# A change to a kernel

A Trainium2 kernel in Tile. Each change is traced through the code before it is run; then its result is given, and at the end why.

## The inputs

From the reference program:

~~~python
D_MODEL = 1024
BATCH = 1
SEQ = 2048
DEPTH = 1
DEC_BATCH = 1
DEC_SEQ = 64
PAST_LEN = 2048
CHUNK = 64
HEAD_DIM = 64
N_HEADS = 8
N_KV_HEADS = 2
GROUP = N_HEADS // N_KV_HEADS
ATTN_WIDTH = N_HEADS * HEAD_DIM
KV_WIDTH = N_KV_HEADS * HEAD_DIM
WINDOW = 128
WIN_CACHE = min(WINDOW, PAST_LEN)
ROPE_THETA = 10000.0
RET_HEADS = 4
RET_HEAD_DIM = 128
RET_WIDTH = RET_HEADS * RET_HEAD_DIM
RET_THETA = 10000.0
MIX_WIDTH = ATTN_WIDTH + RET_WIDTH
D_FF = 4 * D_MODEL
EPS = 1e-6
SPLITS = [ATTN_WIDTH,
          ATTN_WIDTH + KV_WIDTH,
          ATTN_WIDTH + 2 * KV_WIDTH,
          ATTN_WIDTH + 2 * KV_WIDTH + RET_WIDTH,
          ATTN_WIDTH + 2 * KV_WIDTH + 2 * RET_WIDTH,
          ATTN_WIDTH + 2 * KV_WIDTH + 3 * RET_WIDTH]
IN_WIDTH = ATTN_WIDTH + 2 * KV_WIDTH + 4 * RET_WIDTH
kernel_name = 'hymba_swa_sink_retention_stream_step'
_drawn_inputs = setup_inputs
def setup_inputs(seed: int = 0) -> dict:
    key = jax.random.key(seed)
    ks = jax.random.split(key, 16)
    f32 = jnp.float32
    x_prompt = jax.random.normal(ks[0], (BATCH, SEQ, D_MODEL), f32)
    x_sample = jax.random.normal(ks[1], (DEC_BATCH, DEC_SEQ, D_MODEL), f32)
    cache_k = jax.random.normal(ks[2], (DEPTH, DEC_BATCH, WIN_CACHE, N_KV_HEADS, HEAD_DIM), f32)
    cache_v = jax.random.normal(ks[3], (DEPTH, DEC_BATCH, WIN_CACHE, N_KV_HEADS, HEAD_DIM), f32)
    state_ret = jax.random.normal(ks[4], (DEPTH, DEC_BATCH, RET_HEADS, RET_HEAD_DIM, RET_HEAD_DIM), f32)
    norm1 = 1.0 + 0.05 * jax.random.normal(ks[5], (DEPTH, D_MODEL), f32)
    w_in = jax.random.normal(ks[6], (DEPTH, D_MODEL, IN_WIDTH), f32) * D_MODEL ** -0.5
    sinks = 0.5 * jax.random.normal(ks[7], (DEPTH, N_HEADS), f32)
    w_out = jax.random.normal(ks[8], (DEPTH, MIX_WIDTH, D_MODEL), f32) * MIX_WIDTH ** -0.5
    norm2 = 1.0 + 0.05 * jax.random.normal(ks[9], (DEPTH, D_MODEL), f32)
    w_up = jax.random.normal(ks[10], (DEPTH, D_MODEL, D_FF), f32) * D_MODEL ** -0.5
    w_down = jax.random.normal(ks[11], (DEPTH, D_FF, D_MODEL), f32) * D_FF ** -0.5
    norm_f = 1.0 + 0.05 * jax.random.normal(ks[12], (D_MODEL,), f32)
    return {'x_prompt': x_prompt, 'x_sample': x_sample, 'cache_k': cache_k, 'cache_v': cache_v,
            'state_ret': state_ret, 'norm1': norm1, 'w_in': w_in, 'sinks': sinks, 'w_out': w_out,
            'norm2': norm2, 'w_up': w_up, 'w_down': w_down, 'norm_f': norm_f}
def setup_inputs(seed=0):
    import zlib
    import numpy as np
    out = dict(_drawn_inputs(seed))
    spreads = {}
    factors = {'sinks': 64.0}
    for name, (base, spread) in spreads.items():
        noise = np.random.default_rng([zlib.crc32(name.encode()), seed]).standard_normal(out[name].shape)
        drawn = base * np.exp(spread * noise) if base else spread * noise
        out[name] = __import__('jax').numpy.asarray(drawn.astype(out[name].dtype))
    for name, factor in factors.items():
        out[name] = (out[name] * factor).astype(out[name].dtype)
    return out
~~~

## The kernel

This version passes the check below. Parts that the changes do not touch are left out, as marked.

~~~python
import math
from contextlib import ExitStack
import numpy as np
import concourse.bass as bass
import concourse.tile as tile
from concourse import mybir
from concourse.masks import make_identity
from concourse._compat import with_exitstack
F32 = mybir.dt.float32
F32R = mybir.dt.float32r
AF = mybir.ActivationFunctionType
ALU = mybir.AluOpType
AX = mybir.AxisListType
PS = bass.MemoryType.PSUM
DR = bass.MemoryType.DRAM
D = 1024
FF = 4096
SEQ = 2048
DEC = 64
NTOK = SEQ + DEC
NT = SEQ // 128 + 1
EPS = 1e-6
CN = (384, 512, 512)
C0 = (0, 384, 896)
WP = sum(CN)
NB = 352
NBLK = NTOK // NB
NP = 3
PN = 2 * NB
ORDER = (1, 6, 5, 7, 2, 4, 3)
_LOG_G = np.log1p(-np.exp2(np.float32(-5.0) - np.arange(4, dtype=np.float32))).astype(np.float32)
@with_exitstack
def body(ctx, tc, xt, xd, xtok, w1, wout, wup, wdn, gains, sinks, ck, cv, sret, rot, rdec, qdec, dmask,
         yT, nkp, nvp, nrp, nks, nvs, nrs):
    nc = tc.nc
    NK = D // 128
    cp = ctx.enter_context(tc.tile_pool(name="const", bufs=1))
    dp = ctx.enter_context(tc.tile_pool(name="scratch", bufs=1, space=DR))
    late, early, order = ExitStack(), ExitStack(), ExitStack()
    mscr = dp.tile([8, 128, NTOK], F32, name="mscr")
    hscr = dp.tile([NK, 128, NTOK], F32, name="hscr")
    ascr = dp.tile([NP, 7, 128, 4, NB], F32, name="ascr")
    vscr = dp.tile([NP, 7, 128, 16, NB], F32, name="vscr")
    uscr = dp.tile([4, 128, 16, 512], F32, name="uscr")
    sscr = dp.tile([4, 4, 128, 2048], F32, name="sscr")
    idf = cp.tile([128, 128], F32, name="idf")
    make_identity(nc, idf)
    idr = cp.tile([128, 128], F32R, name="idr")
    nc.vector.tensor_copy(idr, idf)
    ones = cp.tile([128, 128], F32R, name="ones")
    nc.vector.tensor_scalar(ones, idf, 0.0, 1.0, op0=ALU.mult, op1=ALU.add)
    gsb = cp.tile([128, 3, NK], F32, name="gsb")
    sk = cp.tile([128, 2, 4], F32, name="sk")
    nsk = cp.tile([128, 2, 4], F32, name="nsk")
    mhalf = cp.tile([128, 3], F32, name="mhalf")
    nc.gpsimd.memset(mhalf, -0.5)
    ss = cp.tile([128, NT], F32, name="ss")
    rs = cp.tile([128, NT], F32, name="rs")
    hrs = cp.tile([128, NT], F32, name="hrs")
    rsv = cp.tile([128, NT, 4], F32, name="rsv")
    def pool(**kw):
        return tc.tile_pool(reuse_waits="tile", **kw)
    qp = ctx.enter_context(tc.tile_pool(name="qp", bufs=8))
    quads = [0]
    def quad(name, dt=F32R, tag=None):
        quads[0] += 1
        return qp.tile([128, 4, NB], dt, name=name, tag=tag or "qab"[1 + (quads[0] - 1) // 8 % 2])
    def split_scaled(t, x, g):
        nc.scalar.activation(t[:, 0], x, AF.Copy, scale=g)
        nc.vector.scalar_tensor_tensor(t[:, 1], x, g, t[:, 0].bitcast(F32), op0=ALU.mult, op1=ALU.subtract)
    k1 = late.enter_context(tc.tile_pool(name="k1", bufs=1))
    wk = late.enter_context(tc.tile_pool(name="wk", bufs=1))
    wB = early.enter_context(tc.tile_pool(name="wB", bufs=8, side="right"))
    xp = early.enter_context(tc.tile_pool(name="xp", bufs=2, side="right"))
    zp = ctx.enter_context(tc.tile_pool(name="zp", bufs=3, space=PS))
    pp = ctx.enter_context(tc.tile_pool(name="pp", bufs=5, space=PS))
    tabs = {}
    last_pool = [None]
    def load_tables(ph):
        h = slice(2 * ph, 2 * ph + 2)
        eng = nc.gpsimd if ph else nc.sync
        qd = k1.tile([128, 2, 128], F32, name="qd")
        dm = k1.tile([128, 2, 128], F32, name="dm")
        dms = k1.tile([64, 2, 64], F32, name="dms")
        eng.dma_start(qd, qdec[:, h])
        eng.dma_start(dm, dmask[:, h])
        eng.dma_start(dms, dmask[0:64, 4 + 2 * ph:6 + 2 * ph, 0:64])
        tabs[ph] = qd, dm, dms
    rd = k1.tile([128, 2, 4], F32, name="rd")
    def load_w(ph, c, k, spare=False, tag=None):
        n = CN[c]
        x = qp.tile([128, 4, NB], F32, name="wraw", tag="b").rearrange("p a n -> p (a n)") if spare else \
            wk.tile([128, 2, 384 if tag == "p" else 256], F32, name="waraw", tag=tag).rearrange("p a n -> p (a n)") if tag else \
            xp.tile([128, 512], F32, name="raw", bufs=6)
        nc.sync.dma_start(x[:, :n], w1[ph, :, k, C0[c]:C0[c] + n])
        return x[:, :n]
    def weights(ph, c, raws=(), ks=range(NK)):
        out = []
        n = CN[c]
        for k in ks:
            x = raws[k]
            s = wB.tile([128, 2, n], F32R, name=f"w1_{ph}_{c}_{k}", tag="c0") if c == 0 else \
                quad(f"w1_{ph}_{c}_{k}", tag="qab"[c]).rearrange("p a n -> p (a n)")[:, :1024].rearrange("p (a n) -> p a n", a=2)
            split_scaled(s, x, gsb[:, 0, k:k + 1])
            out.append(s)
        return out
    def tok(t):
        return t * 128, (128 if t < NT - 1 else DEC)
    def load_x(t, first=False, tag="xr"):
        t0, T = tok(t)
        xr = xp.tile([128, NK, 128], F32, name="xr", tag=tag, bufs=1)
        if T < 128:
            xr = xr.rearrange("p k t -> p (k t)")[:, :NK * T].rearrange("p (k t) -> p k t", k=NK)
        if not first:
            nc.sync.dma_start(xr, xt[:, :, t0:t0 + T] if T == 128 else xd)
        return xr
    def split_x(t, xr, first=False):
        t0, T = tok(t)
        xh = xp.tile([128, NK, 128], F32R, name="xh")
        xl = xp.tile([128, NK, 128], F32R, name="xl") if T == 128 else None
        for a in (slice(0, 4), slice(4, 8)) if first else (slice(0, 8),):
            h = xh[:, a, :T]
            l = xl[:, a, :] if T == 128 else xh[:, a, 64:128]
            nc.scalar.activation(h, xr[:, a, :T], AF.Copy)
            (nc.vector if first else nc.gpsimd).tensor_sub(l, xr[:, a, :T], h.bitcast(F32))
        return xh, xl
    def load_aux(ph, t, tag="xk"):
        t0, T = tok(t)
        rt = xp.tile([128, 384], F32, name="rt")
        if ph == 0:
            xk = xp.tile([128, D], F32, name="xk", tag=tag, bufs=1)
            nc.sync.dma_start(xk[:T], xtok[t0:t0 + T])
            squares[t] = xk
        nc.sync.dma_start(rt[:T], rot[t0:t0 + T])
        return rt
    squares = {}
    last_act, last_dve = [None], [None]
    def token_norm(t):
        t0, T = tok(t)
        xk = squares.pop(t)
        with tc.issue_after(last_act[0].ins) if last_act[0] is not None else ExitStack():
            nc.scalar.activation(xk[:T], xk[:T], AF.Square, accum_out=ss[:T, t:t + 1])
            ms = means[t] = xp.tile([128, 1], F32, name="ms")
            nc.gpsimd.tensor_scalar(ms[:T], ss[:T, t:t + 1], 1.0 / D, EPS, op0=ALU.mult, op1=ALU.add)
            nc.gpsimd.tensor_tensor(rs[:T, t:t + 1], ms[:T], mhalf[:T, 0:1], op=ALU.pow)
    means = {}
    def token_rest(t):
        t0, T = tok(t)
        ms = means.pop(t)
        nc.gpsimd.tensor_scalar(hrs[:T, t:t + 1], rs[:T, t:t + 1], 0.5, None, op0=ALU.mult)
        nc.gpsimd.tensor_scalar(ss[:T, t:t + 1], ms[:T], 4.0 / 128, None, op0=ALU.mult)
        nc.gpsimd.tensor_scalar(rsv[:T, t, :], rd[:T, 0 if T == 128 else 1, :], rs[:T, t:t + 1], None, op0=ALU.mult)
    def xprep(n):
        if n not in xraw:
            xraw[n] = load_x(tiles[n][1])
        return list(split_x(tiles[n][1], xraw[n]))
    def psum(name, dt=F32):
        return pp.tile([128, 512], dt, name=name, tag="w")
    def rotate(dst, z, T, t, nb, hd, cs):
        h = hd // 2
        r = rs[:T, t:t + 1]
        t1 = wk.tile([128, 512], F32, name="rot1", tag="rot1", bufs=2)[:T, :nb * hd].rearrange(
            "p (b d) -> p b d", d=hd)
        t2 = wk.tile([128, 512], F32, name="rot2", tag="rot2", bufs=2)[:T, :nb * hd].rearrange(
            "p (b d) -> p b d", d=hd)
        c, s = cs[:, 0], cs[:, 1]
        def bc(a, w):
            return a.unsqueeze(1).broadcast_to([T, nb, w])
# ... lines 169 to 172 left out
    def new_kw():
        return wk.tile([128, 2, 256], F32R, name="kw", bufs=2)
    def new_hl():
        return wk.tile([128, 128], F32R, name="hl", bufs=3)
    def keys(xs):
        for x, o in xs:
            for d in (o[0:64, 0], o[64:128, 1]):
                nc.scalar.activation(d, x, AF.Copy)
        yield
        for x, o in xs:
            for d in (o[0:64, 1], o[64:128, 0]):
                nc.vector.tensor_sub(d, x, o[0:64, 0].bitcast(F32))
        yield
    class Att:
        pass
    def att_a(c, ph, t, z0, rt, kw, kw_next, hl_prev):
        t0, T = tok(t)
        c.ph, c.t, c.t0, c.T, c.kw, c.kw_next, c.hl_prev, c.nch = ph, t, t0, T, kw, kw_next, hl_prev, T // 64
        zr = c.zr = wk.tile([128, 6, 64], F32, name="zr", bufs=2)
# ... lines 192 to 196 left out
        vd = c.vd = wk.tile([128, 2, 128], F32R, name="vd", bufs=3)
# ... lines 198 to 212 left out
    def att_b(c):
# ... lines 214 to 224 left out
        qT = c.qT = wk.tile([128, 2, 4, 64], F32R, name="qT")
        xs, parts = [], []
        for h in range(2):
            a, b = slice(64 * h, 64 * h + 64), slice(64 - 64 * h, 128 - 64 * h)
            xs.append(pq[a, 0:256].rearrange("p (j c q) -> p j c q", j=2, q=64)[:, :, :nch])
            parts.append([qT[r, :nch, h::2].rearrange("p c j q -> p j c q") for r in (a, b)])
            nc.scalar.activation(parts[h][0], xs[h], AF.Copy)
        next(k)
        for x, (qh, ql) in zip(xs, parts):
            nc.vector.tensor_sub(ql, x, qh.bitcast(F32))
        if c.kw_next is not None:
            nc.vector.tensor_copy(c.kw_next[:, :, 0:128], c.kw[:, :, 128:256].bitcast(F32))
    def att_c(a):
        t, g, kw, qT, nch = a.t, a.ph, a.kw, a.qT, a.nch
        p = a.p = wk.tile([128, 2, 384], F32, name="p")
        mx = wk.tile([128, 4], F32, name="mx")
        ngm = wk.tile([128, 4], F32, name="ngm")
        sm = wk.tile([128, 4], F32, name="sm")
        es = wk.tile([128, 4], F32, name="es")
# ... lines 244 to 278 left out
    def att_d(a):
# ... lines 280 to 283 left out
        K = 128 if n == 2 and t > 0 else 64
# ... lines 285 to 291 left out
        th = wk.tile([128, 512], F32R, name="ph")
        tl = wk.tile([128, 512], F32R, name="pl")
        tm = wk.tile([128, 2, 256], F32R, name="pm")
# ... lines 295 to 305 left out
    def att_e(a):
# ... lines 307 to 309 left out
        for c in range(nch):
            for i, (l, r) in enumerate(a.parts[c]):
                nc.tensor.matmul(po[:, 256 * c:256 * c + 256], l, r, start=i == 0, stop=i == len(a.parts[c]) - 1)
        ob = wk.tile([64, 512], F32, name="ob")
        nc.scalar.activation(ob[:, :nu * 128], po[64:128, :nu * 128], AF.Copy)
        mix = wk.tile([128, 2, 2, 64], F32, name="mix", bufs=2)
        def view(x, h):
            return x[:64, :nu * 128].rearrange("d (c p h q) -> d h p c q", p=2, h=2, q=64)[:, h]
# ... lines 318 to 321 left out
    def ret_a(c, ph, t, z1, rt):
        t0, T = tok(t)
        c.rt0, c.rT, c.rt_, c.h0 = t0, T, t, 2 * ph
        cs = rt[:T, 128:384].rearrange("p (a d) -> p a d", a=2)
        qk = c.qk = wk.tile([128, 4, 128], F32, name="qk", bufs=2)
        rotate(qk[:T], z1[:T].rearrange("p (b d) -> p b d", d=128), T, t, 4, 128, cs)
    def ret_v(c, z2):
        t, T, h0 = c.rt_, c.rT, c.h0
        vs = c.vs = wk.tile([128, 2, 128], F32, name="vs")
        for h in range(2):
            nc.scalar.activation(vs[:T, h], z2[:T, h * 128:h * 128 + 128], AF.Copy,
                                 scale=rsv[:T, t, h0 + h:h0 + h + 1])
        gz = z2[:T, 256:512]
        sig = wk.tile([128, 256], F32, name="sig")
        last_act[0] = nc.scalar.activation(sig[:T], gz, AF.Tanh, scale=hrs[:T, t:t + 1])
        c.sil = sig
        nc.vector.scalar_tensor_tensor(sig[:T], sig[:T], 1.0, gz, op0=ALU.add, op1=ALU.mult)
    def ret_b(c):
        T, h0, qk = c.rT, c.h0, c.qk
        pt = psum("ptr")
        for b in range(4):
            nc.tensor.transpose(pt[:, b * 128:b * 128 + T], qk[:T, b], idf[:T, :T])
        pv = pt.rearrange("p (b n) -> p b n", b=4)[:, :, :T]
        c.rqT = wk.tile([128, 2, 128], F32, name="rqT")
        c.rkT = wk.tile([128, 2, 128], F32, name="rkT")
        nc.vector.tensor_mul(c.rqT[:, :, :T], pv[:, 0:2], tabs[c.ph][0][:, :, :T])
        nc.scalar.activation(c.rkT[:, :, :T], pv[:, 2:4], AF.Copy)
    def ret_c(c):
        T, h0 = c.rT, c.h0
        pss = psum("pss")
        for h in range(2):
            nc.tensor.matmul(pss[:T, h * 128:h * 128 + T], c.rkT[:, h, :T], c.rqT[:, h, :T], start=True, stop=True)
        sd = c.sd = wk.tile([128, 2, 128], F32, name="sd")
        msk = tabs[c.ph][1 if T == 128 else 2]
        nc.vector.tensor_mul(sd[:T, :, :T], pss[:T, :256].rearrange("p (h n) -> p h n", h=2)[:, :, :T], msk)
    def ret_d(c, old):
# ... lines 358 to 367 left out
        s2 = wk.tile([128, 2], F32, name="s2")
        rr = wk.tile([128, 2], F32, name="rr")
        ro = c.ro = wk.tile([128, 2, 128], F32, name="ro")
# ... lines 371 to 375 left out
        for h in range(2):
            o = pst[:, h * 128:h * 128 + 128]
            st = wk.tile([128, 128], F32, name=f"st{h}", bufs=2)
# ... lines 379 to 382 left out
                nc.vector.scalar_tensor_tensor(st, old[h], gC, o, op0=ALU.mult, op1=ALU.add)
            new.append(st)
            if t >= NT - 2:
                nc.gpsimd.dma_start((nrp if t == NT - 2 else nrs)[h0 + h], st)
        for h in range(2):
            nc.vector.scalar_tensor_tensor(ro[:T, h], pr[:T, h * 128:h * 128 + 128], rr[:T, h:h + 1],
                                           c.sil[:T, h * 128:h * 128 + 128], op0=ALU.mult, op1=ALU.mult)
        return new
    def ret_e(c):
        T, h0, t0 = c.rT, c.h0, c.rt0
        prt = psum("prt")
        for h in range(2):
            nc.tensor.transpose(prt[:, h * 128:h * 128 + T], c.ro[:T, h], idf[:T, :T])
        mr = wk.tile([128, 2, 128], F32, name="mr")
        nc.scalar.activation(mr[:, :, :T], prt[:, :256].rearrange("p (h n) -> p h n", h=2)[:, :, :T], AF.Copy)
        nc.gpsimd.dma_start(mscr[4 + h0:6 + h0, :, t0:t0 + T].rearrange("f p n -> p f n"), mr[:, :, :T])
    def load_cache(ph):
        cf = wk.tile([128, 2, 64], F32, name="cf")
        (nc.gpsimd if ph else nc.sync).dma_start(cf[:, 0], cv[:, ph])
        (nc.gpsimd if ph else nc.sync).dma_start(cf[:, 1], ck[:, ph])
        return cf
    def cache_prep(cf):
        hl = new_hl()
        nc.scalar.activation(hl[:, 0:64], cf[:, 0], AF.Copy)
        nc.vector.tensor_sub(hl[:, 64:128], cf[:, 0], hl[:, 0:64].bitcast(F32))
        return hl
    caches = {}
    ws = {}
    st_hist = {}
    att = {}
    kws = {}
    xs = {}
    def load_states(ph):
        for h in range(2):
            st = wk.tile([128, 128], F32, name=f"sts{h}")
            nc.sync.dma_start(st, sret[2 * ph + h])
            st_hist.setdefault((ph, NT - 2, "in"), []).append(st)
    def get_states(ph, t):
        return st_hist.get((ph, t - 1, "in") if t == NT - 1 else (ph, t - 1))
    stages = dict(att_b=att_b, att_c=att_c, att_d=att_d, att_e=att_e, ret_b=ret_b, ret_c=ret_c, ret_e=ret_e)
    def do_stage(name, ph, t):
        c = att[ph, t]
        if name == "att_a":
            if (ph, t) not in kws:
                kws[ph, t] = new_kw()
            if t < NT - 2:
                kws[ph, t + 1] = new_kw()
            if t == NT - 1:
                c.cf = caches.pop(ph, None) or load_cache(ph)
            hl_prev = cache_prep(c.cf) if t == NT - 1 else (att[ph, t - 1].hl if t else None)
            att_a(c, ph, t, c.z[0], xs[ph, t][2], kws[ph, t], kws[ph, t + 1] if t < NT - 2 else None, hl_prev)
        elif name == "ret_a":
            ret_a(c, ph, t, c.z[1], xs[ph, t][2])
        elif name == "ret_v":
            ret_v(c, c.z[2])
        elif name == "ret_d":
            st_hist[ph, t] = ret_d(c, get_states(ph, t))
        else:
            stages[name](c)
    mixes = {}
    def split(h, l, x):
        nc.scalar.activation(h, x, AF.Copy)
        return nc.vector.tensor_sub(l, x, h.bitcast(F32))
    wlast = [None]
    def load_mix(p, f, raw):
        raw = raw[:, :PN]
        nc.sync.dma_start(raw, mscr[f, :, p * PN:p * PN + PN])
        t = quad("mhl").rearrange("p (a n) t -> p a (n t)", a=2)
        split(t[:, 0], t[:, 1], raw)
        mixes.setdefault(p, []).append(t)
    LAT = dict(z0=4.3, b_c=3.4, c_d=6.0, d_e=4.27, z1=3.56, rb_c=1.82, rc_d=1.63, z2_d=1.76, rd_e=5.0, z2_e=4.91, buf=2.43)
    COST = dict(att_b=0.25, att_c=0.85, att_d=0.66, att_e=0.72, ret_b=0.44, ret_c=0.44, ret_d=1.3, ret_e=0.22)
    clock = [0.0]
    done = {}
    queue = []
    def ready(name, n):
        def at(st, m, lat):
            if m < 0:
                return 0.0
            return done[st, m] + LAT[lat] * slow.get(n, 1.0) if (st, m) in done else None
        need = dict(
            att_b=[("z0", n, "z0"), ("att_c", n - 1, "buf"), ("att_e", n - (1 if tiles[n][1] == S else 2), "buf")],
            att_c=[("att_b", n, "b_c"), ("att_d", n - 1, "buf")],
            att_d=[("att_c", n, "c_d"), ("att_e", n - 1, "buf")],
            att_e=[("att_d", n, "d_e")],
            ret_b=[("z1", n, "z1"), ("ret_c", n - 1, "buf"), ("ret_d", n - 2, "buf")],
            ret_c=[("ret_b", n, "rb_c"), ("ret_d", n - 1, "buf")],
            ret_d=[("ret_c", n, "rc_d"), ("z2", n, "z2_d"), ("ret_e", n - 1, "rc_d")],
            ret_e=[("ret_d", n, "rd_e"), ("z2", n, "z2_e")])[name]
        ts = [at(*x) for x in need]
        return None if any(x is None for x in ts) else max(ts)
    def run_ready(limit):
        while True:
            best = None
            for st in queue:
                r = ready(st[0], st[1])
                if r is not None and r <= limit and (best is None or r < best[0]):
                    best = (r, st)
            if best is None:
                return
            r, st = best
            queue.remove(st)
            clock[0] = max(clock[0], r) + COST[st[0]]
            do_stage(st[0], st[2], st[3])
            done[st[0], st[1]] = clock[0]
    def group(ph, t, ci, n_):
        if ci == 0:
            att[ph, t] = Att()
            att[ph, t].z = {}
            queue.extend((st, n_, ph, t) for st in COST)
        xh, xl = xs[ph, t][:2]
        n = CN[ci]
        z = zp.tile([128, 512], F32, name="z")
        for k in range(NK):
            run_ready(clock[0])
            s = ws[ph, ci][k]
            wh, wl = s[:, 0], s[:, 1]
            nc.tensor.matmul(z[:, :n], xh[:, k], wh, start=k == 0, stop=False)
            nc.tensor.matmul(z[:, :n], xh[:, k], wl, start=False, stop=k == NK - 1 and xl is None)
            if xl is not None:
                nc.tensor.matmul(z[:, :n], xl[:, k], wh, start=False, stop=k == NK - 1)
            clock[0] += (2 if xl is None else 3) * n * 0.4237e-3
        if xl is None:
            zb = wk.tile([64, 512], F32, name="zb", tag="ob")
            zz = wk.tile([64, 512], F32, name="zz")
            nc.scalar.activation(zb[:, :n], z[64:128, :n], AF.Copy)
            nc.vector.tensor_add(zz[:, :n], z[0:64, :n], zb[:, :n])
            z = zz
        done[f"z{ci}", n_] = clock[0] + (0.6 if (ci, n_) == (0, 0) else 0)
        att[ph, t].z[ci] = z
        if (n_, ci) != (1, 0):
            do_stage(("att_a", "ret_a", "ret_v")[ci], ph, t)
        else:
            del done["z0", 1]
        if (n_, ci) == (0, 1):
            do_stage("att_a", *tiles[1])
            done["z0", 1] = clock[0]
    slow = {0: 2.4, 1: 2.4, **dict.fromkeys((2, 4, 15, 16, 17, 18, 20, 32), 2.0)}
    S = NT - 1
    units = [(0, u) for u in [(S, 0)] + [(t,) for t in range(1, S - 2)] + [(S - 2, S - 1)]]
    units += [(1, u) for u in [(0, 1)] + [(t,) for t in range(2, S - 1)] + [(S - 1, S)]]
    tiles = [(ph, t) for ph, u in units for t in u]
    groups = [(ph, t, ci) for ph, u in units for ci in range(3) for t in u]
    last_use = {(ph, ci): max(i for i, g in enumerate(groups) if (g[0], g[2]) == (ph, ci))
                for ph in range(2) for ci in range(3)}
    order.enter_context(tc.manual_schedule(engines={mybir.EngineType.PE, mybir.EngineType.SP}))
    idle = psum("idle")
    for _ in range(18):
        nc.tensor.matmul(idle[:, 0:128], idr, ones, start=True, stop=True)
    a, b = tiles[:2]
    xraw = {0: load_x(a[1], True)}
    def load_part(n, k):
        t0, T = tok(tiles[n][1])
        (nc.sync if n else nc.scalar).dma_start(xraw[n][:, k:k + 4, :T], xt[:, k:k + 4, t0:t0 + T] if T == 128 else xd[:, k:k + 4])
    load_part(0, 0)
    nc.scalar.dma_start(gsb, gains)
    load_part(0, 4)
    first = cp.tile([128, 3], F32, name="first")
    nc.scalar.activation(first, mhalf, AF.Copy)
    raws = [load_w(0, 0, k, True) for k in range(NK)]
    x0 = split_x(a[1], xraw[0], True)
    ws[0, 0] = weights(0, 0, raws)
    xraw[1] = load_x(b[1], True, "xk")
    for k in range(2):
        load_part(1, 4 * k)
    x1 = split_x(b[1], xraw[1], True)
    raws = [load_w(0, 1, k, True) for k in range(NK)]
    xs[a] = [*x0, load_aux(*a, "xr")]
    nc.sync.dma_start(rd, rdec)
    ws[0, 1] = weights(0, 1, raws)
    token_norm(a[1])
    raws = [load_w(0, 2, k, tag=(None, None, None, "ph", "pl", "pm", "p")[k]) for k in range(NK - 1)]
    caches[0] = load_cache(0)
    xs[b] = [*x1, load_aux(*b)]
    token_norm(b[1])
    raws.append(load_w(0, 2, NK - 1))
    load_states(0)
    nc.sync.dma_start(sk, sinks)
    nc.gpsimd.tensor_scalar(nsk, sk, -1.0, None, op0=ALU.mult)
    ws[0, 2] = weights(0, 2, raws, range(4))
    def blocks(u):
        j = slice(4 * (u % 4), 4 * (u % 4) + 4)
        return [[x[k, :, j].rearrange("p j c -> p (j c)") if u < 4 else x[k, u - 4] for k in range(4)]
                for x in ((uscr, wup) if u < 4 else (sscr, wdn))]
    COPIES = (("S1", "L21", 0), ("S3", "L11", 2), ("S2", "S1", 12), ("S4", "S2", 24))
    SUMS = (("S1", "L22", 4), ("S3", "L21", 6), ("S2", "L11", 16), ("S4", "L12", 28))
    def sum_step(u, dst, src, half):
        S, L = blocks(u)
        at = dict(zip(("S1", "S2", "S3", "S4", "L11", "L12", "L21", "L22"), S + L))
        if half is None:
            with tc.issue_after(last_pool[0].ins):
                nc.gpsimd.dma_start(at[dst], at[src], accum_op=ALU.add, max_dma_last_dim=8192)
        else:
            c = slice(half * 1024, half * 1024 + 1024)
            nc.sync.dma_start(at[dst][:, c], at[src][:, c])
    change = groups.index((0, S - 2, 0)) - 2
    where = [i for i in range(groups.index((0, 1, 2)), len(groups)) if not change <= i < change + 14]
    PIECES = {3: ((0, 0), (0, 1)), 4: ((0, 2), (0, 3)), 5: ((0, 4), (0, 5), (1, 0), (1, 1)),
              6: ((0, 6), (0, 7), (1, 2), (1, 3)), 7: ((1, 4), (1, 5), (2, 0), (2, 1)),
              8: ((1, 6), (1, 7), (2, 2), (2, 3)), 9: ((2, 4), (2, 5)), 10: ((2, 6), (2, 7))}
    RING = [(c, k) for c in range(3) for k in range(6 if c else NK)]
    ahead = {c: {} for c in range(3)}
    coming = iter(RING)
    def load_ring(n):
        for _ in range(n):
            ck = next(coming, None)
            if ck is not None:
                ahead[ck[0]][ck[1]] = load_w(1, *ck)
    def load_pair(c):
        x = xp.tile([128, 2, 512], F32, name="xk", bufs=1)
        nc.sync.dma_start(x, w1[1, :, 6:8, C0[c]:C0[c] + 512])
        ahead[c].update({6: x[:, 0], 7: x[:, 1]})
    sums = {}
    for u in range(8):
        for dst, src, g in SUMS:
            sums.setdefault(where[7 * u + g], []).append((u, dst, src, None))
        for dst, src, g in COPIES:
            for half in range(2):
                sums.setdefault(where[7 * u + g + half], []).append((u, dst, src, half))
    aux = []
    first_wo = []
    prepared = 0
    for i, (ph, t, ci) in enumerate(groups):
        n_ = tiles.index((ph, t))
        if i == 1:
            load_tables(0)
            with tc.issue_after(last_dve[0].ins):
                ws[0, 2] += weights(0, 2, raws, range(4, NK))
        if (ph, t, ci) == (1, S - 1, 0):
            load_states(1)
        for n in (n_ + 1, n_ + 2):
            if n < len(tiles) and tiles[n] not in xs and (n == n_ + 1 or ci == 2 and groups[i + 1][1] != t
                                                          and groups[i + 1][2] == 2):
                xs[tiles[n]] = xprep(n)
                aux.append((i + (groups[i + 1][:2] == (ph, t)), tiles[n]))
                prepared = i
        n = len(xs)
        if n < len(tiles) and n not in xraw and i >= (prepared + 2 if tiles[n] != (1, 1) else change + 7):
            xraw[n] = load_x(tiles[n][1])
        for u in [u for u in squares if (0, u) in tiles[:n_ + 2] and ci == 0 or (0, u) == tiles[n_]]:
            token_norm(u)
        if aux and aux[0][0] <= i:
            u = aux.pop(0)[1]
            xs[u].append(load_aux(*u))
        if i == change:
            load_ring(6)
        if i == change + 4:
            load_pair(1)
        if i == change + 6:
            n = len(xs)
            assert tiles[n] == (1, 1) and n not in xraw
            xraw[n] = load_x(1)
        group(ph, t, ci, n_)
        for x in sums.pop(i, ()):
            sum_step(*x)
        if (ph, ci) == (0, 2) and i == last_use[0, 2]:
            load_tables(1)
        todo = PIECES.get(i - change, ())
        for c, k in todo:
            ws.setdefault((1, c), []).extend(weights(1, c, ahead[c], (k,)))
        load_ring(sum(x in RING for x in todo))
        if (1, 7) in todo:
            load_pair(2)
        if i == last_use[1, 1]:
            for f in range(8):
                load_mix(0, f, wB.tile([128, 768], F32, name="mraw", tag="c0"))
            raw = xp.tile([128, 1024], F32, name="wo0raw", tag="xr", bufs=1)
            nc.sync.dma_start(raw, wout[0])
            for a in range(2):
                w = xp.tile([128, 2, 512], F32R, name="wo0", tag=("xl", "xk")[a], bufs=2 - a)
                first_wo.append((w[:, 0], w[:, 1]))
            for a in range(2):
                split(*first_wo[a], raw[:, a * 512:a * 512 + 512])
    assert not sums
    nc.sync.dma_start(nks[0:64], ck[64:128])
    nc.sync.dma_start(nvs[0:64], cv[64:128])
    early.close()
    wr = ctx.enter_context(pool(name="wr", bufs=6, side="right"))
    upper = ExitStack()
    wp = upper.enter_context(pool(name="wp", bufs=8, side="right"))
    opened = ExitStack()
    P = {}
    add, sub = nc.vector.tensor_add, nc.vector.tensor_sub
    def wslot(name):
        return wp.tile([128, 2, 512], F32R, name=name, tag="w")
    def rawslot(name):
        return wr.tile([128, 1024], F32, name=name, tag="wr")
    def arslot(name, dt=F32):
        return P["ar"].tile([128, 4, NB], dt, name=name, tag="ar")
    class Norm:
        def split(self, dst, acc, r, t):
            self.dst, self.n, self.m, self.y = dst, acc.shape[-1], t[0], t[1]
            self.h, self.l = r
            nc.vector.tensor_copy(self.h, acc)
            sub(self.l, acc, self.h.bitcast(F32))
        def sums(self):
            self.pn = []
            for c in range(0, self.n, NB):
                pn_ = psum("pn_")[:, :NB]
                nc.tensor.matmul(pn_, ones, self.h[:, c:c + NB], start=True, stop=False)
                nc.tensor.matmul(pn_, ones, self.l[:, c:c + NB], start=False, stop=True)
                self.pn.append(pn_)
        def power(self):
            m, y = self.m, self.y
            for i, pn_ in enumerate(self.pn):
                nc.vector.tensor_scalar(m[:, i * NB:i * NB + NB], pn_, 1.0 / D, EPS, op0=ALU.mult, op1=ALU.add)
            nc.scalar.activation(y, m, AF.Sqrt)
            nc.vector.reciprocal(y, y)
            nc.vector.tensor_mul(m, m, y)
            nc.vector.tensor_mul(m, m, y)
            nc.vector.tensor_scalar(m, m, -0.5, 1.5, op0=ALU.mult, op1=ALU.add)
            nc.vector.tensor_mul(self.dst, y, m)
    def right_sums(r, t):
        sub(t[:, 0:2], r[:, 0:2], r[:, 1::2])
        add(t[:, 2], r[:, 3], t[:, 0])
        sub(t[:, 3], r[:, 2], t[:, 2])
    RIGHT = {1: 0, 2: 1, 3: 2, 5: 3, 7: 4, 6: 5, 4: 6}
    LEFT = {5: 0, 6: 1, 7: 2, 3: 3}
    PLAIN = {1: 0, 2: 1, 4: 3}
    def load_wout(d):
        raw = rawslot("woraw")
        nc.sync.dma_start(raw, wout[d])
        out = []
        for i in range(2):
            s = wslot("wo")
            wlast[0] = split(s[:, 0], s[:, 1], raw[:, i * 512:i * 512 + 512])
            out.append((s[:, 0], s[:, 1]))
        return out
    def out_part(p, hooks):
        n0 = p * PN
        acc = None
        for d in range(NK):
            w = wnext.pop()
            if (p, d) != (NP - 1, NK - 1):
                wnext.append(load_wout((d + 1) % NK))
            mix = mixes[p]
            xres = P["op"].tile([128, PN], F32, name="xres", bufs=3) if P else rawslot("xres")[:, :PN]
            nc.sync.dma_start(xres, xt[:, d, n0:n0 + PN])
            for b in range(2):
                cs = slice(b * NB, b * NB + NB)
                po = zp.tile([128, 512], F32, name="y", tag="z") if d % 2 or not P else psum("y")
                for f in range(8):
                    if not P:
                        run_ready(clock[0])
                        clock[0] += 0.48
                    wh, wl = (w[f // 4][a][:, f % 4 * 128:f % 4 * 128 + 128] for a in range(2))
                    mh, ml = mix[f][:, 0, cs], mix[f][:, 1, cs]
                    nc.tensor.matmul(po[:, :NB], wh, mh, start=f == 0, stop=False)
                    nc.tensor.matmul(po[:, :NB], wh, ml, start=False, stop=False)
                    nc.tensor.matmul(po[:, :NB], wl, mh, start=False, stop=f == 7)
                with ExitStack() if P else tc.issue_after(wlast[0].ins):
                    add(xres[:, cs], po[:, :NB], xres[:, cs])
            nc.sync.dma_start(hscr[d, :, n0:n0 + PN], xres)
            sq = P["rp"].tile([128, PN], F32, name="sq", bufs=2) if P else rawslot("sq")[:, :PN]
            nc.scalar.activation(sq, xres, AF.Square)
            if acc is not None:
                nc.gpsimd.tensor_add(sq, sq, acc)
            acc = sq
            for h in hooks.get(d, ()):
                h()
        return acc
    def norm_part(p, slot):
        n = Norm()
        def split():
            r, t = (slot(*x).rearrange("p (a n) t -> p a (n t)", a=2) for x in (("nr", F32R), ("nt", F32)))
            n.split(P["rs2"][:, p * PN:p * PN + PN], accs[p], (r[:, 0], r[:, 1]), (t[:, 0], t[:, 1]))
        return split, n.sums, n.power
    def a_sums(p, slot):
        n0 = p * PN
        r, t = {}, {}
        def load(k):
            r[k] = slot("ra")
            nc.sync.dma_start(r[k].rearrange("p (i n) t -> p i (n t)", i=2),
                              hscr.rearrange("(i k) p n -> k p i n", i=2)[k, :, :, n0:n0 + PN])
        def compute(k):
            t[k] = slot("ta")
            for i in range(2):
                x = r[k][:, 2 * i:2 * i + 2].rearrange("p n t -> p (n t)")
                nc.vector.scalar_tensor_tensor(x, x, gsb[:, 1, 4 * i + k:4 * i + k + 1], P["rs2"][:, n0:n0 + PN],
                                               op0=ALU.mult, op1=ALU.mult)
            right_sums(r[k], t[k])
        def store(k):
            nc.sync.dma_start(ascr[p, 0, :, k], r[k][:, 0])
            nc.sync.dma_start(ascr[p, 1:3, :, k].rearrange("o p n -> p o n"), r[k][:, 2:4])
            nc.sync.dma_start(ascr[p, 3:7, :, k].rearrange("o p n -> p o n"), t[k])
        return load, compute, store
    def a_load(p, i):
        r = arslot("rr")
        nc.sync.dma_start(r, ascr[p, RIGHT[i]])
        return r
    def a_split(r):
        h, l = quad("ah"), quad("al")
        split(h, l, r)
        return h, l
    A, accs, wnext = {}, {}, []
    def later(f, *a):
        return lambda: f(*a)
    def opslot(name, dt=F32):
        return P["op"].tile([128, 4, NB], dt, name=name, tag="as", bufs=5)
    def next_mix(p, f):
        load_mix(p, f, rawslot("mraw"))
    def phase1_done():
        while queue:
            run_ready(1e9)
        order.close()
        late.close()
        P["ar"] = ctx.enter_context(pool(name="ar", bufs=2))
        P["rp"] = upper.enter_context(pool(name="rp", bufs=1, side="right"))
        P["op"] = opened.enter_context(pool(name="op", bufs=1, side="right"))
        P["rs2"] = P["rp"].tile([128, NTOK], F32, name="rs2")
    wnext.append(first_wo)
    hooks = {d: [later(next_mix, 1, 2 * (d - 2) + k) for k in range(2)] for d in range(2, 6)}
    hooks[2].insert(0, phase1_done)
    accs[0] = out_part(0, hooks)
    n = norm_part(0, opslot)
    steps = a_sums(0, opslot)
    hooks = {d: [] for d in range(NK)}
    for d in range(3):
        hooks[d].append(n[d])
    for k in range(4):
        hooks[2 + k] += [later(next_mix, 2, 2 * k + x) for x in range(2)]
        hooks[3 + k].append(later(steps[1], k))
    for k in range(4):
        hooks[4 + k].insert(0, later(steps[2], k))
        hooks[2 + k].append(later(steps[0], k))
    accs[1] = out_part(1, hooks)
    n = norm_part(1, opslot)
    hooks = {d: [] for d in range(NK)}
    for d in range(3):
        hooks[4 + d].append(n[d])
    rr = []
    def a_next(k):
        if k > 1:
            A[0, ORDER[k - 2]] = a_split(rr.pop(0))
        rr.append(a_load(0, ORDER[k]))
    for k in range(6):
        hooks[max(k - 1, 0)].append(later(a_next, k))
    accs[2] = out_part(2, hooks)
    a_next(6)
    for i in ORDER[5:]:
        A[0, i] = a_split(rr.pop(0))
    opened.close()
    def up_weights(j):
        src = {}
        for n, i in enumerate(ORDER):
            if n % 2 == 0:
                r = rawslot("upr")
            x = r[:, n % 2 * 512:n % 2 * 512 + 512]
            nc.sync.dma_start(x, wup[PLAIN[i], :, j] if i in PLAIN else uscr[LEFT[i], :, j])
            src[i] = x
        return src
    def up_pair(p, j, after):
        src = up_weights(j)
        a, b, c = psum("a"), psum("b"), zp.tile([128, 512], F32, name="c", tag="z")
        bank = {1: a, 2: a, 6: b, 7: b, 4: b, 5: c, 3: c}
        pc, u2, u3 = (up.tile([128, NB], F32, name=n, bufs=2) for n in ("pc", "u2", "u3"))
        C = up.tile([128, 8, NB], F32, name="C", bufs=2)
        for i in ORDER:
            w = wslot("wu")
            split(w[:, 0], w[:, 1], src[i])
            ah, al = A[p, i]
            o = bank[i][:, :NB]
            for k in range(4):
                wh, wl = (w[:, x, k * 128:k * 128 + 128] for x in range(2))
                nc.tensor.matmul(o, wh, ah[:, k], start=k == 0 and i in (1, 6, 5), stop=False, skip_group_check=True)
                nc.tensor.matmul(o, wh, al[:, k], start=False, stop=False, skip_group_check=True)
                nc.tensor.matmul(o, wl, ah[:, k], start=False, stop=k == 3 and i in (2, 4, 3), skip_group_check=True)
            if i == 1:
                nc.scalar.activation(pc, o, AF.Copy)
# ... lines 852 to 863 left out
        V = C[:, 0:4]
# ... lines 865 to 869 left out
    with pool(name="up", bufs=1, side="right") as up:
        for p in range(NP):
            def after(i):
                if j == 15 and p + 1 < NP:
                    A[p + 1, i] = a_split(a_load(p + 1, i))
            for j in range(16):
                up_pair(p, j, after)
                if p == 0 and j == 0:
                    n2 = norm_part(2, arslot)
                if p == 0 and 1 <= j <= 3:
                    n2[j - 1]()
                if p + 1 < NP:
                    if j == 4:
                        steps = a_sums(p + 1, arslot)
                    if 4 <= j < 12 and j % 2 == 0:
                        steps[0](j // 2 - 2)
                    elif 4 < j < 12:
# ... lines 887 to 892 left out
    DOWN = (1, 2, 6, 7, 4, 5, 3)
    count = [0]
    def bank():
        count[0] += 1
        return (zp.tile([128, 512], F32, name="y", tag="z") if count[0] % 8 in (1, 4, 7) else psum("y"))[:, :NB]
    def left(i, d, first=False):
        out = []
        for g in range(2):
# ... lines 901 to 903 left out
            if first:
                w = [wr.tile([128, 1024], F32R, name="wd0", tag="wr") for _ in range(2)]
            else:
                x = wd.tile([128, 2, 1024], F32R, name="wd", tag="wd")
# ... lines 908 to 911 left out
    def right(p, i, c):
        r = arslot("rv")
        nc.sync.dma_start(r, vscr[p, RIGHT[i], :, 4 * c:4 * c + 4])
        h, l = quad("vh"), quad("vl")
        split(h, l, r)
        return h, l
    def residual(p, q):
        i, n = q // 10 - 1, q % 10 - 1
        t = xp2.tile([128, 4, NB], F32, name=f"H{q}")
        n0 = p * PN + n * NB
        nc.sync.dma_start(t, hscr[4 * i:4 * i + 4, :, n0:n0 + NB].rearrange("k p n -> p k n"))
        return t
    def tmp(name, dt):
        return xp2.tile([128, NB], dt, name=name)
    def final_norm(n0, acc, ys):
        n = Norm()
        rs = tmp("ry", F32)
        def scale():
            n.power()
            for i, y in enumerate(ys):
                for k in range(4):
                    nc.vector.scalar_tensor_tensor(y[:, k], y[:, k], gsb[:, 2, 4 * i + k:4 * i + k + 1], rs,
                                                   op0=ALU.mult, op1=ALU.mult)
                nc.sync.dma_start(yT[4 * i:4 * i + 4, :, n0:n0 + NB].rearrange("k p n -> p k n"), y)
        return (lambda: n.split(rs, acc, (tmp("nah", F32R), tmp("nal", F32R)), (tmp("nm", F32), tmp("ny", F32)))), \
            n.sums, scale
    class Sum:
        def __init__(self):
            self.acc = None
        def __call__(self, y):
            if self.acc is None:
                self.acc = xp2.tile([128, NB], F32, name="acc", bufs=2)
                nc.scalar.activation(self.acc, y, AF.Square)
                return
            sq = xp2.tile([128, NB], F32, name="sq", bufs=2)
            nc.scalar.activation(sq, y, AF.Square)
            nc.gpsimd.tensor_add(self.acc, self.acc, sq)
    CUTS = ((0, 128), (128, 256), (256, NB))
    def last_norm(n0, parts, ys):
        pt = [bank() for _ in CUTS]
        for i, x in enumerate(parts):
            for j, (a, e) in enumerate(CUTS):
                nc.tensor.matmul(pt[j][:e - a, 0:2], x[:, a:e], onesf[:, 0:2], start=i == 0, stop=i == len(parts) - 1)
        m = tmp("nm", F32)
        for j, (a, e) in enumerate(CUTS):
# ... lines 957 to 971 left out
    W = {steps[0]: left(*steps[0][1:], True)}
    R = {prods[0]: [right(0, DOWN[0], c) for c in range(4)]}
    pending = {}
    for n, (p, i, d) in enumerate(steps):
        last = p == NP - 1
        if d == 0 and i == DOWN[0]:
            H = {q: residual(p, q) for q in (11, 21, 22, 12)}
            X1 = xp2.tile([128, 4, NB], F32, name="X1")
            U3 = xp2.tile([128, 4, NB], F32, name="U3")
            s1, s2 = Sum(), Sum()
        if n + 1 < len(steps):
            W[steps[n + 1]] = left(*steps[n + 1][1:])
        m = prods.index((p, i)) + 1
        if m < len(prods):
            R.setdefault(prods[m], []).append(right(*prods[m], d))
        w, v = W.pop((p, i, d)), R[p, i]
# ... lines 988 to 1016 left out
        elif i == 3 and last and d == 3:
            s2.last = xp2.tile([128, NB], F32, name="sq", bufs=2)
# ... lines 1019 to 1021 left out
        elif i == 3:
            add(h[12], o, h[12])
            s2(h[12])
        if last and i in (5, 3):
            q = 22 if i == 5 else 12
            g = 4 * (q // 10 - 1) + d
            nc.scalar.activation(h[q], h[q], AF.Copy, scale=gsb[:, 2, g:g + 1])
        if n in pending:
            pending.pop(n)()
        if d == 3 and (i == 4 or i == 3 and not last):
            steps3 = final_norm(p * PN, s1.acc, (H[11], H[21])) if i == 4 else \
                final_norm(p * PN + NB, s2.acc, (H[12], H[22]))
# ... lines 1034 to 1036 left out
_FA = np.array([
# ... lines 1038 to 1042 left out
_FR = np.array([
# ... lines 1044 to 1052 left out
def _rot_table():
    pos = np.arange(NTOK).astype(np.float32)[:, None]
    out = []
    for f in (_FA, _FR):
        ang = (pos * f[None, :]).astype(np.float32).astype(np.float64)
        c, s = np.cos(ang), np.sin(ang)
        out += [c, c, -s, s]
    return np.ascontiguousarray(np.concatenate(out, axis=1).astype(np.float32))
def _decay_tables():
    lg = _LOG_G.astype(np.float64)
    i = np.arange(128.0)
    rd = np.zeros((128, 2, 4))
    for a, C in enumerate((128, 64)):
        rd[:, a, :] = np.exp(lg[None, :] * (C - 1 - i)[:, None]) * 128.0 ** -0.5
    qd = np.broadcast_to(np.exp(lg[:, None] * (i + 1)[None, :])[None], (128, 4, 128))
    causal = (i[None, :] >= i[:, None]).astype(np.float64)
    dm = np.concatenate([causal[:, None, :] * np.exp(-lg * C)[None, :, None] for C in (128, 64)], axis=1)
    return [np.ascontiguousarray(a.astype(np.float32)) for a in (rd, qd, dm)]
_OUT_SHAPES = [(8, 128, NTOK), (128, 2, 64), (128, 2, 64), (4, 128, 128), (128, 2, 64), (128, 2, 64), (4, 128, 128)]
def _arrays(x_prompt, x_sample, cache_k, cache_v, state_ret, norm1, w_in, sinks, w_out, norm2, w_up, w_down, norm_f):
# ... lines 1073 to 1077 left out
    for ph in range(2):
# ... lines 1079 to 1084 left out
        phs.append(wp.reshape(8, 128, WP).transpose(1, 0, 2))
    w1 = f(np.stack(phs, 0))
    wup = f(np.asarray(w_up)[0].reshape(2, 4, 128, 2, 16, 128).transpose(3, 0, 2, 4, 1, 5).reshape(4, 128, 16, 512))
    wout = f(np.asarray(w_out)[0].reshape(8, 128, 8, 128).transpose(2, 1, 0, 3).reshape(8, 128, 1024))
# ... lines 1089 to 1093 left out
    rd, qd, dm = _decay_tables()
    return dict(xt=xt, xd=f(xt[:, :, SEQ:]), xtok=f(xa), w1=w1, wout=wout, wup=wup, wdn=wdn,
                gains=gains, sinks=sk, ck=f(np.asarray(cache_k)[0, 0]), cv=f(np.asarray(cache_v)[0, 0]),
                sret=f(np.asarray(state_ret)[0, 0]), rot=_rot_table(), rdec=rd, qdec=qd, dmask=dm)
def kernel(**inputs):
# ... lines 1099 to 1103 left out
    for name, a in ins.items():
        arrays[f"in_{name}"] = a
        args.append(nc.dram_tensor(f"in_{name}", a.shape, mybir.dt.from_np(a.dtype), kind="ExternalInput").ap())
    for i, shape in enumerate(_OUT_SHAPES):
        args.append(nc.dram_tensor(f"out_{i}", shape, F32, kind="ExternalOutput").ap())
    with tile.TileContext(nc, schedule_with_timeline_sim=True) as tc:
        body(tc, *args)
    r = run_bass_kernel_spmd(nc, [arrays], core_ids=[0])
    o = [np.asarray(r.results[0][f"out_{i}"]) for i in range(len(_OUT_SHAPES))]
    y = np.ascontiguousarray(o[0].reshape(D, NTOK).T)
    return (y[None, :SEQ], y[None, SEQ:], o[1][None, None], o[2][None, None], o[3][None, None],
            o[4][None, None], o[5][None, None], o[6][None, None])
~~~

## The check

Each version is built for the chip and then run in the instruction-level simulator with its race detector on. The run must end, and the outputs must be finite and agree with the reference within bounds. A version can fail by a data race, a semaphore race, a deadlock, NaN or inf, wrong values, a read of memory that it has not written, or a refusal by the build. The simulator fills memory that was never written with NaN and refuses most reads of bytes that still belong to an earlier tile. Tile gives a tile its slot at its first write; tiles of one tag take their slots in the order in which the code first writes them, while other ready work may be reordered; a deadlock over slots is found when the kernel is built. The race detector takes semaphore waits and drains, with what follows from them, as order. Queue order serves between TensorE's matmuls and transposes, except in the row-tile case below; on another engine it does not order a compute instruction's write after an earlier compute instruction's read, whatever the distance. It also counts as data races, when nothing orders them, two engines on one PSUM bank and 32-partition quadrant, reads included; two matmuls from different row tiles of one tiling mode into one bank and quadrant; and two Pool instructions in which different Q7 cores both read or both write the same 16 partitions, the cores being counted from each operand's start partition. A wait on an engine's compute instruction covers its earlier compute instructions. Most reads of SBUF or PSUM bytes last written under another tensor's name are refused, padding included.

## Change 1, to the kernel above

~~~diff
--- before.py
+++ after.py
@@ -580,18 +580,13 @@
     PIECES = {3: ((0, 0), (0, 1)), 4: ((0, 2), (0, 3)), 5: ((0, 4), (0, 5), (1, 0), (1, 1)),
               6: ((0, 6), (0, 7), (1, 2), (1, 3)), 7: ((1, 4), (1, 5), (2, 0), (2, 1)),
               8: ((1, 6), (1, 7), (2, 2), (2, 3)), 9: ((2, 4), (2, 5)), 10: ((2, 6), (2, 7))}
-    RING = [(c, k) for c in range(3) for k in range(6 if c else NK)]
     ahead = {c: {} for c in range(3)}
-    coming = iter(RING)
+    coming = iter([(c, k) for c in range(3) for k in range(NK)])
     def load_ring(n):
         for _ in range(n):
             ck = next(coming, None)
             if ck is not None:
                 ahead[ck[0]][ck[1]] = load_w(1, *ck)
-    def load_pair(c):
-        x = xp.tile([128, 2, 512], F32, name="xk", bufs=1)
-        nc.sync.dma_start(x, w1[1, :, 6:8, C0[c]:C0[c] + 512])
-        ahead[c].update({6: x[:, 0], 7: x[:, 1]})
     sums = {}
     for u in range(8):
         for dst, src, g in SUMS:
@@ -626,12 +621,8 @@
             xs[u].append(load_aux(*u))
         if i == change:
             load_ring(6)
-        if i == change + 4:
-            load_pair(1)
-        if i == change + 6:
-            n = len(xs)
-            assert tiles[n] == (1, 1) and n not in xraw
-            xraw[n] = load_x(1)
+            n = tiles.index((1, 1))
+            xraw[n] = load_x(1, tag="xk")
         group(ph, t, ci, n_)
         for x in sums.pop(i, ()):
             sum_step(*x)
@@ -640,9 +631,7 @@
         todo = PIECES.get(i - change, ())
         for c, k in todo:
             ws.setdefault((1, c), []).extend(weights(1, c, ahead[c], (k,)))
-        load_ring(sum(x in RING for x in todo))
-        if (1, 7) in todo:
-            load_pair(2)
+        load_ring(len(todo))
         if i == last_use[1, 1]:
             for f in range(8):
                 load_mix(0, f, wB.tile([128, 768], F32, name="mraw", tag="c0"))
~~~

### Trace

1. The diff, hunk by hunk.
 - Hunk 1: `RING` goes. `coming` now yields all 24 pairs (c, k), so k = 6, 7 of c = 1, 2 come through `load_w` into tag "raw" (xp, bufs=6). `load_pair`, which used tag "xk" (bufs=1, 4096 bytes per partition), goes.
 - Hunk 2: `load_pair(1)` at change + 4 and the "xr" load of tile (1, 1) at change + 6 go. At i == change, `xraw[n] = load_x(1, tag="xk")` is added after `load_ring(6)`.
 - Hunk 3: `load_ring(len(todo))` replaces the filtered count, and `load_pair(2)` goes.

2. Positions. NT = 17, S = 16. The last phase-0 units are (13,) and (14, 15). `change = groups.index((0, S - 2, 0)) - 2`, so change-1 = (0,13,0), change = (0,13,1), +1 = (0,13,2), +2 = (14,0), +3 = (15,0), +4 = (14,1), +5 = (15,1), +6 = (14,2), +7 = (15,2), +8 = (1,0,0), +9 = (1,1,0), +10 = (1,0,1).

3. Ring count. Does every `weights(1, c, ahead[c], (k,))` find its key?
 - change: loads (0,0..5), 6 live.
 - +3: uses (0,0),(0,1), loads (0,6),(0,7), 6 live.
 - +4: uses (0,2),(0,3), loads (1,0),(1,1).
 - +5: uses (0,4),(0,5),(1,0),(1,1), loads (1,2..5).
 - +6: uses (0,6),(0,7),(1,2),(1,3), loads (1,6),(1,7),(2,0),(2,1).
 - +7: uses (1,4),(1,5),(2,0),(2,1), loads (2,2..5).
 - +8: uses (1,6),(1,7),(2,2),(2,3), loads (2,6),(2,7).
 - +9 and +10 use the last four, and the iterator is empty.
 Total 24, never more than 6 live after a step, and each load comes one trip or more before its use. No key is missing, and each load finds a slot whose users were traced earlier. The count closes.

4. Shapes. `load_w` for c = 1, 2 writes `x[:, :512]` of a [128, 512] tile and `split_scaled` reads exactly that. `load_x(1, tag="xk")` makes [128, 8, 128] F32, 4096 bytes, equal to `xk` at [128, 1024]. T = 128, so `xt[:, :, 128:256]` fits. No growth and no unwritten bytes.

5. Does the normal path load tile (1,1) a second time? The general load tests `n not in xraw`, and `xprep` tests it as well. `xraw[tiles.index((1, 1))]` is set at change, so there is no second load. Rebinding `n` harms nothing, since `group` takes `n_`.

6. Who else holds "xk"? In phase 0 `load_aux` allocates `xk` with `tag=tag, bufs=1`. `xprep` of 14 is at change-1 (first trip with n_ = 13), and aux gets index change-1+1 = change because `groups[i + 1][:2] == (ph, t)`. So `load_aux` of 14 runs at change, just before the new `load_x`. Its reader, `token_norm(14)`, comes at change+2, by `(0, u) in tiles[:n_ + 2] and ci == 0`.

7. Is the new load stuck behind xk14? Its DMA waits on SP for the Square of 14 to finish. That Square needs xk14's DMA (earlier on SP) and, through `issue_after`, the Tanh of tile 13, which comes from group change+1. The matmuls of that group read xs of 13, already split, so nothing there waits on a later SP entry. What stands behind on SP, `load_x` of 15 at change+1 (prepared = change-1, plus 2), is first needed by its split at change+2. This wait ends.

8. Next holder: xk15. `xprep` of 15 is at change+2 (n_ = 14's index, n_+1). The n_+2 clause did not fire at change+1, because `groups[i + 1][2] == 2` is false for (14,0). `groups[change+3][:2]` is (0,15), not (0,14), so aux has index change+2 and `load_aux` of 15 runs on that trip with tag "xk". In code order the first writes of the tag are xk14, x(1,1), xk15. So the DMA of xk15 needs x(1,1) released.

9. When is x(1,1) released? Its only reader is `split_x` in `xprep` of (1,1).
 - At change+3, n_+1 is (1,0).
 - At change+6 the n_+2 clause holds (next group is (15,2)) but names (1,0), already in xs.
 - At change+7 the next group is (1,0,0) with ci 0, so the clause is false.
 - At change+8, n_ is (1,0) and n_+1 is (1,1): the split is traced here, six trips after xk15's write.

10. Can that split run while xk15 waits, since ACT and Pool are freely scheduled? Its output xh has tag "xh", bufs=2, and tiles of one tag are first written in code order: 14, 15, (1,0), (1,1). So xh of (1,0) must be written first, by ACT from xraw of (1,0). When is that x loaded? At change+2, len(xs) points to (1,0) after the xprep, but `i >= prepared + 2` fails with prepared = change+2. At change+3 `xprep` itself calls `load_x` on `nc.sync`. `manual_schedule(engines={PE, SP})` keeps SP in code order, so this DMA stands behind xk15's DMA.

11. The cycle: xk15's DMA waits for the slot held by x(1,1). That slot waits for the split of (1,1), which waits for xh of (1,0), which needs the DMA of x(1,0), which stands behind xk15's DMA on SP. No bufs value opens it, since "xk" has bufs=1.
 A second chain points the same way: `rt` of 15 and the ring loads from change+3 on sit behind xk15 too, and `rotate` needs `rs` of 15, which only `token_norm(15)` on xk15 gives.

12. Is z (3 slots) alone enough to block? Which z tiles hold the slots is not traced here, so z alone is not taken as proof. The verdict rests on step 11, which does not use it. The left-out parts of att_a and rotate do not enter that cycle.

13. Before the change, the order on "xk" was xk14 at change, xk15 at change+2, the pair at change+4. Each holder's reader came without the next holder, and x(1,1) sat in "xr" after xk15 had been issued. The early load puts a long-lived tile ahead of a short-lived one in a single-slot tag.

14. Weighing. Ring count, keys and shapes close. No race is seen, as Tile places the waits. The slot cycle of step 11 exists on every schedule and is found while the kernel is built, before any value is computed. The forecast is a deadlock over the "xk" slot.

Verdict before the run: it deadlocks (chance of passing: 3 in 100).

### Result

The version deadlocked.

~~~text
DeadlockException: Deadlock detected!
Tile qd_4287 (needed by I-4290, InstDMACopy from kernel.py::85) is waiting for a slot of tag 'qd' (without tag= or offset=, a tile's tag is its name) of pool 'k1' (bufs=1); all of that tag's slots are held by qd_325.
Tile dm_4288 (needed by I-4291, InstDMACopy from kernel.py::86) is waiting for a slot of tag 'dm' (without tag= or offset=, a tile's tag is its name) of pool 'k1' (bufs=1); all of that tag's slots are held by dm_326.
Tile xk_3831 (needed by I-3832, InstDMACopy from kernel.py::132) is waiting for a slot of tag 'xk' (without tag= or offset=, a tile's tag is its name) of pool 'xp' (bufs=1); all of that tag's slots are held by xr_3682.
Tile z_4117 (needed by I-4118, InstMatmult from kernel.py::500) is waiting for a slot of tag 'z' (without tag= or offset=, a tile's tag is its name) of pool 'zp' (bufs=3); all of that tag's slots are held by z_3934, z_4009, z_4065.
If the tiles on a line above must be live at the same time, raise bufs= for their tag or give some of them another tag.
  line 1098, in kernel: with tile.TileContext(nc, schedule_with_timeline_sim=True) as tc:
~~~

## Trying a fix

Step 11 found this fault. In the message's xk line, xk_3831 is tile 15's token-major copy and the holder xr_3682 is x(1,1) from `load_x(1, tag="xk")`. The patch puts the early load behind xk15 and behind the trace of its reader, `token_norm(15)` at change + 3.

~~~diff
--- before.py
+++ after.py
@@ -622,4 +622,5 @@
         if i == change:
             load_ring(6)
+        if i == change + 4:
             n = tiles.index((1, 1))
             xraw[n] = load_x(1, tag="xk")
~~~

At change + 4 the load follows xk15's Square, whose inputs are all issued earlier, as the old pair load did. The next "xk" tile, `wo0`, comes after x(1,1) is split at change + 8. Both loads have 4096 bytes per partition. The risk is the 24-entry ring: its six slots now carry k = 6 and 7 of c = 1 and 2 too, but each refill follows the splits that free its slots. Chance of passing: 91 in 100.

The patched version passed the check.

The run confirms that the build orders all instructions and the check passes with the load at `change + 4`; the patched version was not run on a chip. The patch cures the fault for the check. It gives up four trips of the intended lead, yet still loads two trips before the kernel's old `change + 6`. Tag "xr" at `change + 6`, the old place, is another place to mend. The ring hunks passed only together with it.

## Why change 1 failed

The deciding rule is Tile's, a settled rule of the check: tiles of one tag take slots in the code order of their first writes. The fixed queue order comes from `manual_schedule`, the single slot from `bufs=1`. Before the change, the load of (1, 1) stood at `change + 6` in "xr", so every "xk" holder could be released without the next one.

On a chip. The build stops while the instructions are being ordered, so no program exists and nothing reaches a chip.

The trace in hindsight. Steps 8 to 11 decided it, and their cycle holds. Step 11 has one false clause, "No bufs value opens it": a second "xk" slot would let the `xk` of 15 be written, and the message itself suggests raising bufs. Whether it fits in space is not run. Step 6 also slips in "n_ = 13": `tiles` begins with 16 and 0, so `n_` is 14 for tile 13; the trip `change` - 1 that it gives is right. Step 12 left the z slots open; the message shows all three held, yet does not say by which groups. The ring and shape changes that steps 3 and 4 closed also stand in the patched version, which passed. The deciding cycle does not rest on left-out lines; the second chain of step 11 does in part, since the lines of `rotate` that would use `rs` are not printed.

To carry over. When a load is moved earlier into a single-slot tag, list that tag's first writes in code order, and check that no reader of the new holder depends on the next holder, or on an instruction that stands behind the next holder's load in a manually ordered queue.
